# A change to a kernel

A Trainium2 kernel in Tile. Each change is traced through the code before it is run; then its result is given, and at the end why.

## The inputs

From the reference program:

~~~python
D_MODEL = 2048
BATCH = 1
SEQ = 256
DEPTH = 2
GRID_W = 64
CTX_LEN = 256
HEAD_DIM = 128
GDN_HEADS = 8
NA_HEADS = 8
GDN_WIDTH = GDN_HEADS * HEAD_DIM
NA_WIDTH = NA_HEADS * HEAD_DIM
GDN_CONV = 5
GDN_CHUNK = 64
NA_KH = 8
NA_KW = 16
SC_CONV = 3
FFN_HIDDEN = -(-8 * D_MODEL // (3 * 256)) * 256
ROPE_THETA = 10000.0
NORM_EPS = 1e-6
EVEN_SEGS = (GDN_WIDTH, GDN_WIDTH, NA_WIDTH, NA_WIDTH, 2 * GDN_HEADS, 2 * GDN_HEADS, GDN_WIDTH, NA_WIDTH, GDN_WIDTH)
N_CTX_SEGS = 6
kernel_name = 'hybrid_gdn_natten_shortconv_dit'
_drawn_inputs = setup_inputs
def setup_inputs(seed: int = 0) -> dict:
    key = jax.random.key(seed)
    ks = iter(jax.random.split(key, 32))
    n_even, n_odd = (DEPTH + 1) // 2, DEPTH // 2
    f32 = jnp.float32
    d = D_MODEL
    def normal(shape, scale):
        return jax.random.normal(next(ks), shape, f32) * scale
    def gain(shape):
        return 1.0 + normal(shape, 0.02)
    dt = jnp.exp(jax.random.uniform(next(ks), (n_even, 2, GDN_HEADS), f32,
                                    minval=math.log(1e-3), maxval=math.log(1e-1)))
    a_log = jnp.log(jax.random.uniform(next(ks), (n_even, 2, GDN_HEADS), f32, minval=1.0, maxval=16.0))
    mix_w = GDN_WIDTH + NA_WIDTH
    return {
        'x': normal((BATCH, SEQ, d), 1.0),
        'c': normal((BATCH, d), 1.0),
        'ctx': normal((BATCH, CTX_LEN, d), 1.0),
        'c_ctx': normal((d,), 1.0),
        'ada_w': normal((DEPTH, d, 6 * d), 0.5 * d ** -0.5),
        'ada_b': normal((DEPTH, 6 * d), 0.02),
        'norm_mix': gain((DEPTH, d)),
        'norm_ffn': gain((DEPTH, d)),
        'ffn_w_gate': normal((DEPTH, d, FFN_HIDDEN), d ** -0.5),
        'ffn_w_up': normal((DEPTH, d, FFN_HIDDEN), d ** -0.5),
        'ffn_w_down': normal((DEPTH, FFN_HIDDEN, d), FFN_HIDDEN ** -0.5),
        'final_norm': gain((d,)),
        'ev_w_in': normal((n_even, d, sum(EVEN_SEGS)), d ** -0.5),
        'ev_conv': normal((n_even, GDN_CONV, 3 * GDN_WIDTH), GDN_CONV ** -0.5),
        'ev_a_log': a_log,
        'ev_dt_bias': dt + jnp.log(-jnp.expm1(-dt)),
        'ev_gdn_norm': gain((n_even, HEAD_DIM)),
        'ev_rpb': normal((n_even, NA_HEADS, 2 * NA_KH - 1, 2 * NA_KW - 1), 0.1),
        'ev_w_out': normal((n_even, mix_w, d), mix_w ** -0.5),
        'od_w_in': normal((n_odd, d, 3 * d), d ** -0.5),
        'od_conv': normal((n_odd, SC_CONV, d), SC_CONV ** -0.5),
        'od_w_out': normal((n_odd, d, d), d ** -0.5),
    }
def setup_inputs(seed=0):
    import zlib
    import numpy as np
    out = dict(_drawn_inputs(seed))
    spreads = {}
    factors = {'norm_mix': 4.565,
     'norm_ffn': 7.271,
     'final_norm': 2.784,
     'ev_gdn_norm': 8.0,
     'ev_rpb': 8.0}
    for name, (base, spread) in spreads.items():
        noise = np.random.default_rng([zlib.crc32(name.encode()), seed]).standard_normal(out[name].shape)
        drawn = base * np.exp(spread * noise) if base else spread * noise
        out[name] = jnp.asarray(drawn.astype(out[name].dtype))
    for name, factor in factors.items():
        out[name] = (out[name] * factor).astype(out[name].dtype)
    return out
~~~

## The kernel

This version passes the check below. Parts that the changes do not touch are left out, as marked.

~~~python
import math
from contextlib import ExitStack
import numpy as np
import concourse.bass as bass
import concourse.tile as tile
from concourse import mybir
import concourse._compat as _compat
def _warn_once_fixed(msg, *args, **kwargs):
    kwargs.pop("level", None)
_compat.warn_once_per_call_stack = _warn_once_fixed
_compat.log.warn_once_per_call_stack = _warn_once_fixed
try:
    bass.log.warn_once_per_call_stack = _warn_once_fixed
except Exception:
    pass
F32 = mybir.dt.float32
F32R = mybir.dt.float32r
AF = mybir.ActivationFunctionType
OP = mybir.AluOpType
AX = mybir.AxisListType
D = 2048
KT = D // 128
FH = 5632
FK = FH // 128
EPS = 1e-6
HD = 128
RAW = 4
G2 = 4
XDT = 2
CV = 4
GH = 6
YO = (2, 0, 1, 3)
NPT = 1
P_INV = (30, 32, 82, 84)
AB = 6
AHEAD = 6
LAG = 3
LATER = 2
R_QB = 0.6
R_KB = 1.8
R_ZA = 1.5
R_WO = 2.0
NST = 3
TAIL = 2
HEAD = 2
PO = 96
PS0 = 255
PS1 = 160
PS = (PS0, PS1)
RAW2 = 6
SP2 = 4
C_KA, C_VA, C_KB, C_VB, C_AB, C_QA, C_QB, C_ZA = 0, 1024, 2048, 3072, 4096, 4128, 5152, 6176
CO = {}
_o = 0
for _n, _w in [("ident", 128), ("le", 128), ("ge", 128), ("gt", 128), ("lt", 128), ("ones", 128),
               ("cos", 128), ("sin", 128), ("band", 64), ("sel", 2), ("flip", 128), ("fold", 32), ("pick", 15)]:
    CO[_n] = (_o, _w)
    _o += _w
NCST = _o
def shape_constants():
# ... lines 61 to 63 left out
    def put(n, a):
        o, w = CO[n]
        t[:, o:o + w] = a
# ... lines 67 to 70 left out
    put("lt", p < f)
    put("ones", 1.0)
    inv = (np.float32(10000.0) ** (-np.arange(32, dtype=np.float32) / np.float32(32))).astype(np.float32)
    tok = np.arange(256)
# ... lines 75 to 89 left out
def body(tc, x, c, ctx, c_ctx, ada_w, ada_b, norm_mix, norm_ffn, ffn_w_gate, ffn_w_up, ffn_w_down,
# ... lines 91 to 93 left out
    PE, ACT, DVE, POOL, SP = nc.tensor, nc.scalar, nc.vector, nc.gpsimd, nc.sync
    PSUM = bass.MemoryType.PSUM
    Stack = ExitStack
    root = Stack()
    class Rows:
        def __init__(self, p):
            self.p = p
        def tile(self, shape, dtype, **kw):
            n = int(np.prod(shape[1:]))
            m = -(-n // 16) * 16
            if m == n:
                return self.p.tile(shape, dtype, **kw)
            t = self.p.tile([shape[0], m], dtype, **kw)[:, 0:n]
            if len(shape) == 2:
                return t
            names = "abcd"[:len(shape) - 1]
            return t.rearrange(f"p ({' '.join(names)}) -> p {' '.join(names)}", **dict(zip(names, shape[1:])))
    def pool(name, bufs=1, stack=root, **kw):
        if kw.get("space") is not bass.MemoryType.DRAM:
            kw.setdefault("reuse_waits", "tile")
        p = stack.enter_context(tc.tile_pool(name=name, bufs=bufs, **kw))
        return p if "space" in kw else Rows(p)
    cpool = pool("const")
    edge = pool("edge", side="right").p.tile([128, 120], F32, name="edge")
# ... lines 118 to 122 left out
    dram = pool("scratch", space=bass.MemoryType.DRAM)
    def mmt():
        return mm.tile([128, 512], F32, name="mm", tag="mm")
    small = [sm]
    def smt():
        small.append(small.pop(0))
        return small[0].tile([128, 512], F32, name="sm", tag="sm")
    flip = [0]
    def copy(dst, src):
        flip[0] ^= 1
        if flip[0]:
            ACT.activation(dst, src, AF.Copy)
        else:
            DVE.tensor_copy(dst, src)
    def acopy(dst, src):
        ACT.activation(dst, src, AF.Copy)
    def split(hi, lo, src, eng=None):
        ACT.activation(hi, src, AF.Copy)
        (eng or DVE).tensor_tensor(lo, src, hi, op=OP.subtract)
    cs = cpool.tile([128, NCST], F32, name="cs")
    def C(n):
        o, w = CO[n]
        return cs[:, o:o + w]
    ident = C("ident")
    pick = cpool.tile([128, 15], F32R, name="pick")
    ones = C("ones")
    def transpose(dst, src):
        n = src.shape[0]
        return PE.transpose(dst, src, ident[:n, :n])
    cT = cpool.tile([128, 32], F32, name="cT")
    vecT = cpool.tile([128, 112], F32, name="vecT")
    evcT = cpool.tile([128, 120], F32, name="evcT")
    sh0 = cpool.tile([128, KT, 2], F32, name="sh0")
    sc0 = cpool.tile([128, KT, 2], F32, name="sc0")
# ... lines 157 to 160 left out
    for l_, s_ in ((0, 3), (1, 0), (1, 3)):
        shc[l_, s_] = cpool.tile([128, KT], F32, name=f"sh{l_}{s_}")
        scc[l_, s_] = cpool.tile([128, KT], F32, name=f"sc{l_}{s_}")
    gcol[0, 2] = cpool.tile([128, KT], F32, name="g02")
    for l_, s_ in ((0, 2), (0, 5), (1, 2), (1, 5)):
        row_d[l_, s_] = dram.tile([16, 128], F32, name=f"row{l_}{s_}")
    def rstd(pool_, ss, shape, n, mean, tag):
        v = pool_.tile(shape, F32, name=tag + "v", tag=tag + "v", bufs=1)
        s = pool_.tile(shape, F32, name=tag + "s", tag=tag + "s", bufs=1)
        r = pool_.tile(shape, F32, name=tag + "r", tag=tag + "r", bufs=2)
        DVE.tensor_scalar(v, ss, 1.0 / mean, EPS, op0=OP.mult, op1=OP.add)
        ACT.activation(s, v, AF.Sqrt)
        DVE.reciprocal(r, s)
        DVE.tensor_tensor(s, r, r, op=OP.mult)
        DVE.scalar_tensor_tensor(s, s, -0.5, v, op0=OP.mult, op1=OP.mult)
        DVE.scalar_tensor_tensor(r, s, 1.5, r, op0=OP.add, op1=OP.mult)
        return r
    def load_w(segs, k0, nk):
        W = sum(s[2] for s in segs)
        raw = wp["pool"].tile([128, nk, W], F32, name="raw", tag="raw", bufs=wp["raw"])
        o = 0
        for ap, c0, w in segs:
            SP.dma_start(raw[:, :, o:o + w], ap.rearrange("(k p) n -> p k n", p=128)[:, k0:k0 + nk, c0:c0 + w])
            o += w
        return raw.rearrange("p k n -> p (k n)")
    last_lo = [None]
    def split_w(raw, behind=None):
        hi = wp["pool"].tile([128, 1024], F32R, name="whi", tag="whi", bufs=wp["split"])
        lo = wp["pool"].tile([128, 1024], F32R, name="wlo", tag="wlo", bufs=wp["split"])
        with Stack() as order:
            for ins in behind or ():
                order.enter_context(tc.issue_after(ins.ins))
            acopy(hi, raw)
            last_lo[0] = DVE.tensor_tensor(lo, raw, hi, op=OP.subtract).ins
        return hi, lo
    def w_steps(segs, ks, behind=None):
        W = sum(s[2] for s in segs)
        nk = 1024 // W
        for g in range(0, len(ks), nk):
            assert ks[g + nk - 1] == ks[g] + nk - 1
            hi, lo = split_w(load_w(segs, ks[g], nk), behind if g // nk in (2, 3) else None)
            for j in range(nk):
                yield ks[g] + j, hi[:, j * W:(j + 1) * W], lo[:, j * W:(j + 1) * W]
    last_mm = [None]
# ... lines 205 to 217 left out
    def tm_stream(segs, ks, lhs, toks, evac, normed=None):
        head = HEAD if normed else 1
        W = sum(s[2] for s in segs)
        nb = W // 512
        ps = [[None] * nb for _ in toks]
        for i, group in grouped(((k, (hi, lo) + lhs(k)) for k, hi, lo in w_steps(segs, ks, normed)), len(ks), head):
            last = i == len(ks) - 1
            if not last:
                for ti, t in enumerate(toks if group else ()):
                    for g, (hi, lo, lh, ll) in enumerate(group):
                        first = i < head and g == 0
                        a, b = lh(t), ll(t)
                        for n in range(nb):
                            if first:
                                ps[ti][n] = mmt()
                            PE.matmul(ps[ti][n], a, hi[:, n * 512:(n + 1) * 512], start=first, stop=False)
                            PE.matmul(ps[ti][n], a, lo[:, n * 512:(n + 1) * 512], start=False, stop=False)
                        for n in range(nb):
                            last_mm[0] = PE.matmul(ps[ti][n], b, hi[:, n * 512:(n + 1) * 512], start=False, stop=False).ins
            else:
                for ti, t in enumerate(toks):
                    for n in range(nb):
                        for hi, lo, lh, ll in group:
                            c_ = slice(n * 512, (n + 1) * 512)
                            PE.matmul(ps[ti][n], lh(t), hi[:, c_], start=False, stop=False)
                            PE.matmul(ps[ti][n], lh(t), lo[:, c_], start=False, stop=False)
                            PE.matmul(ps[ti][n], ll(t), hi[:, c_], start=False, stop=hi is group[-1][0])
                        evac(ti, n, ps[ti][n])
            yield
    def fm_stream(segs, ks, ws, evac, bank=None):
        nf = sum(s[2] for s in segs) // 128
        ps = [None] * nf
        for i, group in grouped(((k, (k, hi, lo)) for k, hi, lo in w_steps(segs, ks)), len(ks)):
            for f in range(nf):
                if i == 0:
                    ps[f] = (bank or mmt)()
                for g, (k, hi, lo) in enumerate(group):
                    a, b = hi[:, f * 128:(f + 1) * 128], lo[:, f * 128:(f + 1) * 128]
                    if i == 0:
                        PE.matmul(ps[f][:, 0:len(ws) * 256], a, h0[:, 0:len(ws) * 256], start=True, stop=False)
                    for j, (wt, mv) in enumerate(((a, h_hi), (a, h_lo), (b, h_hi))):
                        for n, w in enumerate(ws):
                            if j or i:
                                last_mm[0] = PE.matmul(ps[f][:, n * 256:(n + 1) * 256], wt, mv(w, k), start=False,
                                                       stop=i == len(ks) - 1 and g == len(group) - 1 and j == 2 and w == ws[-1]).ins
                if i == len(ks) - 1:
                    evac(f, ps[f])
            yield
    def ada_done(l, seg, kind, gamma, fs_, p):
        if kind == "sc":
            DVE.scalar_tensor_tensor(scc[l, seg - 1][:, fs_], p, 1.0, gamma[:, fs_], op0=OP.add, op1=OP.mult)
        else:
            DVE.tensor_copy((shc if kind == "sh" else gcol)[l, seg][:, fs_], p)
    closing = []
    def ada_job(pool_, l, seg, kind, gamma=None):
        wr = ada_w[l].rearrange("(k p) n -> p k n", p=128)
        def close(acc, blk):
            fs_ = slice(blk * 8, (blk + 1) * 8)
            at = pool_.tile([128, 32, 32], F32, name="accT", tag="accT", bufs=1)
            ar = pool_.tile([128, 8, 4], F32, name="accR", tag="accR", bufs=1)
            DVE.transpose(at.rearrange("p b r -> p (b r)"), acc)
            for _ in range(LATER):
                yield
            DVE.tensor_reduce(ar.rearrange("p k b -> p (k b)"), at, axis=AX.X, op=OP.add)
            for _ in range(LATER):
                yield
            p = smt()
            for b in range(4):
                PE.matmul(p[b * 32:b * 32 + 32, 0:8], C("fold"), ar[:, :, b], start=True, stop=True)
            if kind == "row":
                gc = pool_.tile([128, 8], F32, name="gcol8", tag="gcol8", bufs=1)
                acopy(gc, p[:, 0:8])
                pc = smt()
                transpose(pc[0:8, 0:128], gc)
                g = pool_.tile([16, 128], F32, name="grow", tag="grow", bufs=1)[0:8]
                acopy(g, pc[0:8, 0:128])
                ACT.dma_start(row_d[l, seg][fs_], g)
            else:
                ada_done(l, seg, kind, gamma, fs_, p[:, 0:8])
        for blk in range(2):
            c0 = seg * D + blk * 1024
            acc = pool_.tile([128, 1024], F32, name="acc", tag="acc", bufs=1)
            POOL.memset(acc, 0.0)
            SP.dma_start(acc[0:1, :], ada_b[l:l + 1, c0:c0 + 1024])
            for k in range(KT):
                raw = pool_.tile([128, 1024], F32, name="araw", tag="araw", bufs=2)
# ... lines 304 to 310 left out
    def ada_close():
        for _ in closing[0]:
            yield
    def ada_mixer(pool_, parts):
        wr = ada_w[0].rearrange("(k p) n -> p k n", p=128)
        blocks = [(seg, kind, gamma, b) for seg, kind, gamma in parts for b in range(4)]
        accs, raws = {}, {}
        def load(i):
            n, k = divmod(i, KT)
            if n >= len(blocks):
                return
            seg, b = blocks[n][0], blocks[n][3]
            c0 = seg * D + b * 512
            if not k:
                acc = accs[n] = pool_.tile([128, 512], F32, name="acc", tag="acc", bufs=2)
                POOL.memset(acc, 0.0)
                SP.dma_start(acc[0:1, :], ada_b[0:1, c0:c0 + 512])
            raws[i] = pool_.tile([128, 512], F32, name="araw", tag="araw", bufs=AB)
            SP.dma_start(raws[i], wr[:, k, c0:c0 + 512])
        def total(i):
            n, k = divmod(i, KT)
            with tc.issue_after(last_lo[0]):
                DVE.scalar_tensor_tensor(accs[n], raws.pop(i), cT[:, k:k + 1], accs[n], op0=OP.mult, op1=OP.add)
        def close(n):
            seg, kind, gamma, b = blocks[n]
            acc = accs.pop(n)
            p = smt()
            for f in range(4):
                PE.matmul(p[:, f:f + 1], acc[:, f * 128:(f + 1) * 128], ones[:, 0:1], start=True, stop=True)
            ada_done(0, seg, kind, gamma, slice(b * 4, b * 4 + 4), p[:, 0:4])
            if kind == "row" and b == 3:
                p = smt()
                transpose(p[0:16, 0:128], gcol[0, seg])
                g = pool_.tile([16, 128], F32, name="grow", tag="araw", bufs=AB)
                DVE.tensor_copy(g, p[0:16, 0:128])
                SP.dma_start(row_d[0, seg], g)
        for i in range(AHEAD):
            load(i)
        N = len(blocks) * KT
        for i in range(N + LAG):
            if i < N:
                total(i)
                load(i + AHEAD)
            if i >= KT + LAG - 1 and (i - LAG + 1) % KT == 0:
                close((i - LAG + 1) // KT - 1)
            yield
    def load_row(l, seg):
        r = rpool.tile([128, D], F32, name="row", tag="row", bufs=1)
        src = row_d[l, seg]
        ACT.dma_start(r, bass.AP(tensor=src.tensor, offset=src.offset, ap=[[0, 128], [1, D]]))
        return r
    class Pump:
        def __init__(self, jobs, steps, total):
            self.it = (s for j in jobs for s in j)
            self.rate = total / max(steps, 1)
            self.due = 0.0
            self.done = False
        def __call__(self, n=1):
            self.due += self.rate * n
            while self.due >= 1.0 and not self.done:
                self.due -= 1.0
                try:
                    next(self.it)
                except StopIteration:
                    self.done = True
        def finish(self):
            for _ in self.it:
                pass
            self.done = True
    later = []
    def defer(f, *args):
        later.append((f, args))
    def flush():
        while later:
            f, args = later.pop(0)
            f(*args)
    plan = []
    steps = [0]
    def drive(stream, pump=None, n=1, every=1, counts=False):
        for i, _ in enumerate(stream):
            steps[0] += counts
            while counts and plan and plan[0][0] <= steps[0]:
                plan.pop(0)[1]()
            if later and i % every == every - 1:
                f, args = later.pop(0)
                f(*args)
            if pump:
                pump(n)
    hlstk, hcstk = Stack(), Stack()
    hlp = pool("h_lat", stack=hlstk)
    hcp = pool("h_ctx", stack=hcstk)
    h0 = hlp.tile([128, 512], F32R, name="h0")
    hs_hi = (hlp.tile([128, KT - 1, 256], F32R, name="hlhi"), hcp.tile([128, KT - 1, 256], F32R, name="hchi"))
    hs_lo = (hlp.tile([128, KT, 256], F32R, name="hllo"), hcp.tile([128, KT, 256], F32R, name="hclo"))
    def h_hi(w, k):
        return hs_hi[w][:, k - 1, :] if k else h0[:, w * 256:(w + 1) * 256]
    def h_lo(w, k):
        return hs_lo[w][:, k, :]
    gdp = pool("gd", bufs=2, stack=hlstk, space=PSUM)
    def gdt():
        return gdp.tile([128, 512], F32, name="gd", tag="gd")
    st = Stack()
    sp = pool("start", stack=st, side="right")
    crow = sp.tile([32, 128], F32, name="crow")
    SP.dma_start(crow[0:16, :], c.rearrange("o (k p) -> (o k) p", p=128))
    SP.dma_start(crow[16:32, :], c_ctx.rearrange("(k p) -> k p", p=128))
    SP.dma_start(cs[:, 0:128], cst[:, 0:128])
    csil = sp.tile([32, 128], F32, name="csil")
# ... lines 419 to 422 left out
    cT2 = sp.tile([128, KT, 32], F32, name="cT2")
    POOL.memset(cT2, 0.0)
    DVE.tensor_copy(cT2[:, :, 0:2], p[:, 0:32].rearrange("p (w k) -> p k w", w=2))
    xn = sp.tile([128, 4, D], F32, name="xn")
    vrow = sp.tile([112, 128], F32, name="vrow")
    erow = sp.tile([120, 128], F32, name="erow")
# ... lines 429 to 431 left out
    brow = sp.tile([32, 128], F32, name="brow")
    bT = sp.tile([128, 32], F32, name="bT")
# ... lines 434 to 439 left out
    wv = ev_w_in[0]
    ks = list(range(KT))
    def lhsh(k):
        return (lambda t: h_hi(t // 2, k)[:, (t % 2) * 128:(t % 2) * 128 + 128],
                lambda t: h_lo(t // 2, k)[:, (t % 2) * 128:(t % 2) * 128 + 128])
    def start_block(b):
        pr = smt()
        for g in range(0, KT, 4):
            raw = sp.tile([128, 4, 2, 256], F32, name="araw0", tag="araw0", bufs=4)
            for s in range(2):
                SP.dma_start(raw[:, :, s, :], adr[:, g:g + 4, s, b * 256:(b + 1) * 256])
            for j in range(4):
                PE.matmul(pr[32 * j:32 * j + 32, :], cT2[:, g + j, :], raw[:, j].rearrange("p s n -> p (s n)"),
                          start=g == 0, stop=g == KT - 4)
        return pr
    def start_tokens(b, pr, beside):
        mrow = sp.tile([128, 512], F32, name="mrow", tag="mrow", bufs=2)
# ... lines 457 to 470 left out
        for k in range(2 * b, 2 * b + 2):
# ... lines 472 to 474 left out
            for w in range(2):
                m = sp.tile([128, 256], F32, name="modt", tag="modt", bufs=4)
# ... lines 477 to 480 left out
    def token_stats():
# ... lines 482 to 484 left out
        ss = sp.tile([128, 4], F32, name="ss")
        junk = sp.tile([128, D], F32, name="junk")
# ... lines 487 to 501 left out
    alog = epool.tile([128, 16], F32, name="alog")
    dtb = epool.tile([128, 16], F32, name="dtb")
    gnb = epool.tile([128, 128], F32, name="gnb")
    scale = HD ** -0.5
    kd = dram.tile([128, 4, 8, 128], F32, name="kd")
    vd_ = dram.tile([128, 4, 8, 128], F32, name="vd_")
    kTd = dram.tile([128, 2, 8, 256], F32, name="kTd")
    qTd = dram.tile([128, 8, 256], F32, name="qTd")
    cosT, sinT = C("cos"), C("sin")
    def hslice(d_, t0, n, q):
        return d_[:, t0:t0 + n, q * 4:q * 4 + 4, :].rearrange("p t h e -> p t (h e)")
    def conv_silu(x_, seqs, ft):
        o = kvp.tile([128, 512], F32, name="cv", tag="cv", bufs=CV)[:, 0:seqs * 256]
        ov = o.rearrange("p (s t) -> p s t", s=seqs)
        xv = x_.rearrange("p (s t) -> p s t", s=seqs)
        def tap(i):
            return evcT[:, i * 24 + ft:i * 24 + ft + 1]
# ... lines 519 to 525 left out
    def head_evac(n, q, c0, done, sums):
        st_ = {}
        def f(i_, p):
            st_[i_] = kvp.tile([128, 512], F32, name="hst", tag="hst", bufs=6)[:, 0:n * 128]
            copy(st_[i_], p[:, 0:n * 128])
            if i_ < 3:
                return
            out_t = gw.tile([128, 4, 4, 128], F32, name="hq", tag="xdT", bufs=XDT)
            ss = kvp.tile([128, 4, 4], F32, name="hss", tag="hss", bufs=2) if sums else None
            cvs = {}
            def front(i):
                cvs[i] = conv_silu(st_[i], n // 2, c0 + q * 4 + i)
            def back(i):
                pt = smt()
                for t in range(n):
                    ins = transpose(pt[:, t * 128:(t + 1) * 128], cvs[i][:, t * 128:(t + 1) * 128])
                    if not t:
                        tc.keep_in_program_order(ins)
                acopy(out_t[:, 0:n, i, :], pt[:, 0:n * 128].rearrange("p (t e) -> p t e", t=n))
                if sums:
                    sq = kvp.tile([128, 128], F32, name="sq", tag="sq", bufs=1)
                    for t in range(n):
                        ACT.activation(sq, out_t[:, t, i, :], AF.Square, accum_out=ss[:, t, i:i + 1])
            for g_, i in ((front, 0), (front, 1), (front, 2), (back, 0), (front, 3), (back, 1), (None, 0), (back, 2), (back, 3)):
                if g_:
                    defer(g_, i)
                else:
                    defer(lambda: None)
            defer(done, out_t, ss)
        return f
    def normalise(xt, n, rs_):
        for t in range(n):
# ... lines 558 to 560 left out
            if t < 2:
# ... lines 562 to 564 left out
                r = kvp.tile([128, 2, 4, 64], F32, name="rope", tag="rope", bufs=1)
# ... lines 566 to 571 left out
    def to_features(dst, src, pst):
        for g in range(2):
            pt = pst()
            for i in range(2):
                for t in range(2):
                    transpose(pt[:, i * 256 + t * 128:i * 256 + (t + 1) * 128], src[:, t, g * 2 + i, :])
            copy(dst[:, g * 2:g * 2 + 2, :], pt.rearrange("p (i e) -> p i e", i=2))
    def ka_evac(q):
        def done(kt, ss):
            normalise(kt, 4, rstd(kvp, ss, [128, 4, 4], 16, 1.0, "rk"))
            SP.dma_start(hslice(kd, 0, 4, q), kt.rearrange("p t h e -> p t (h e)"))
        return head_evac(4, q, 0, done, True)
    def va_evac(q):
        def done(vt, ss):
            SP.dma_start(hslice(vd_, 0, 4, q), vt.rearrange("p t h e -> p t (h e)"))
        return head_evac(4, q, 8, done, False)
    def qa_evac(q):
        def done(qt, ss):
            rq = rstd(kvp, ss[:, 0:2], [128, 2, 4], 8, 1.0, "rq")
            DVE.tensor_scalar(rq, rq, scale, None, op0=OP.mult)
            normalise(qt, 2, rq)
            for g in range(2):
                qf = kvp.tile([128, 2, 256], F32, name="qf", tag="cv", bufs=CV)
                pt = smt()
                for i in range(2):
                    for t in range(2):
                        transpose(pt[:, i * 256 + t * 128:i * 256 + (t + 1) * 128], qt[:, t, g * 2 + i, :])
                copy(qf, pt.rearrange("p (i e) -> p i e", i=2))
                SP.dma_start(qTd[:, q * 4 + g * 2:q * 4 + g * 2 + 2, :], qf)
        return head_evac(2, q, 16, done, True)
    sums = start_block(0)
    token_stats()
    ka = [ka_evac(q) for q in range(2)]
    s0 = fm_stream([(wv, C_KA, 512)], ks, [0, 1], ka[0])
    s1 = fm_stream([(wv, C_KA + 512, 256)], ks, [0, 1], ka[1], gdt)
    def in_turn(*streams):
        while True:
            for s_ in streams:
                next(s_)
                yield
    both = in_turn(s0, s1)
    for b in range(8):
        start_tokens(b, sums, both if b else iter(()))
        if b < 7:
            sums = start_block(b + 1)
    st.close()
    rstk = Stack()
    adap = pool("ada", stack=rstk, side="right")
    gw = pool("gdn", stack=rstk, side="right")
    kvs = Stack()
    kvp = pool("kv", stack=kvs, side="right")
    ACT.dma_start(gnb, ev_gdn_norm[0:1, :].to_broadcast([128, 128]))
    ACT.dma_start(alog, ev_a_log.rearrange("o d h -> o (d h)").to_broadcast([128, 16]))
# ... lines 625 to 627 left out
    pump = Pump([ada_mixer(adap, [(2, "row", None), (3, "sh", None), (4, "sc", g_ffn[0])])], 1, 1)
    drive(fm_stream([(wv, C_KA + 768, 256)], ks, [0, 1], lambda f, p: ka[1](f + 2, p)), every=2)
    abstk = Stack()
    abp = pool("ab", stack=abstk)
    abr = gw.tile([128, KT, 32], F32, name="abr", tag="m2", bufs=G2)
    abw = gw.tile([128, KT, 64], F32R, name="abw", tag="ktok", bufs=1)
    ACT.dma_start(abr, wv.rearrange("(k p) n -> p k n", p=128)[:, :, C_AB:C_AB + 32])
    split(abw[:, :, 0:32], abw[:, :, 32:64], abr)
    pw = smt()
    for w in range(2):
        o = pw[:, w * 256:(w + 1) * 256]
        for k in ks:
            if k:
                PE.matmul(o[0:32], abw[:, k, 0:32], h_lo(w, k), start=False, stop=False)
            PE.matmul(o[0:64], abw[:, k, :], h_hi(w, k), start=k == 0, stop=k == KT - 1)
            if not k:
                PE.matmul(o[0:32], abw[:, k, 0:32], h_lo(w, k), start=False, stop=False)
    abs_ = gw.tile([64, 512], F32, name="abs", tag="m2", bufs=G2)
    acopy(abs_, pw[0:64, :])
    pab = smt()
    for t in range(4):
        PE.matmul(pab[:, t * 32:(t + 1) * 32], abs_[:, t * 128:(t + 1) * 128], C("fold")[0:64, :], start=True, stop=True)
    gsh = [128, 2, 4, 8]
    g_t = epool.tile(gsh, F32, name="g_t")
    beta = epool.tile(gsh, F32, name="beta")
    eg = epool.tile([128, 3, 2, 4, 8], F32, name="eg")
    negegc = epool.tile(gsh, F32, name="negegc")
    brest = epool.tile(gsh, F32, name="brest")
    epool.tile([128, 48], F32, name="pad_e")
    def gates():
        w = abp
        ab = w.tile([128, 4, 2, 2, 8], F32, name="ab")
        DVE.tensor_copy(ab, pab[:, 0:128].rearrange("p (t s d h) -> p t s d h", t=4, s=2, d=2))
        av = w.tile(gsh, F32, name="av")
        u = w.tile(gsh, F32, name="gu")
        z = w.tile(gsh, F32, name="gz")
        t2 = w.tile(gsh, F32, name="gt2")
        ea = w.tile([128, 16], F32, name="ea")
# ... lines 666 to 700 left out
    state = gw.tile([128, 2, 8, 128], F32, name="state")
    def g4(name, tag, bufs=1):
        return gw.tile([128, 1024], F32, name=name, tag=tag, bufs=bufs)
    def g2(name, bufs=G2):
        return gw.tile([128, 4, 128], F32, name=name, tag="m2", bufs=bufs)
    def decay(d, tt, q):
        gm = g2("gm")
        DVE.tensor_tensor(gm, C(("gt", "lt")[d])[:, None, :].to_broadcast([128, 4, 128]),
                          g_t[:, d, tt, q * 4:q * 4 + 4, None].to_broadcast([128, 4, 128]), op=OP.mult)
        pD = gdt()
        for i in range(4):
            PE.matmul(pD[:, i * 128:(i + 1) * 128], gm[:, i, :], C(("le", "ge")[d]), start=True, stop=True)
        em = g2("em")
        ACT.activation(em, pD.rearrange("p (i e) -> p i e", i=4), AF.Exp)
        return em
    def load_tok(tag, d_, t0, q):
        t = g4(tag, tag).rearrange("p (t h e) -> p t h e", t=2, h=4)
        SP.dma_start(t.rearrange("p t h e -> p t (h e)"), hslice(d_, t0, 2, q))
        return t
    def load_feat(tag, src, pool_=None, bufs=1):
        t = (pool_ or gw).tile([128, 1024], F32, name=tag, tag=tag, bufs=bufs).rearrange("p (h t) -> p h t", h=4)
        SP.dma_start(t, src)
        return t
    def chunk_matrices(seq):
        t0 = 2 * seq
        n64 = gw.tile([128, 16, 64], F32, name="n64", tag="n64", bufs=1)
        n32 = gw.tile([128, 16, 32], F32, name="n32", tag="n32", bufs=1)
        dgs = g4("dgs", "diag").rearrange("p (n c) -> p n c", n=32)
        for q in range(2):
# ... lines 730 to 733 left out
            if not seq:
                qT = load_feat("qT", qTd[:, q * 4:q * 4 + 4, :], lg, 1)
                ATs.append(lg.tile([128, 16, 128], F32, name="AT", tag="AT", bufs=2))
            for ti in range(2):
                tok = slice(ti * 128, ti * 128 + 128)
                nt = gw.tile([128, 2, 4, 128], F32, name="nt", tag="lsol", bufs=1)
# ... lines 740 to 767 left out
        nd64 = dram.tile([128, 16, 64], F32, name="nd64", tag="nd64", bufs=2)
        nd32 = dram.tile([128, 16, 32], F32, name="nd32", tag="nd32", bufs=2)
        SP.dma_start(nd64, n64)
        SP.dma_start(nd32, n32)
        dl = dram.tile([4, 32, 32, 32], F32, name="dl", tag="dl", bufs=2)
# ... lines 773 to 788 left out
        dz = dram.tile([2, 4, 2, 2, 8, 1024], F32, name="dz", tag="dz", bufs=2)
# ... lines 790 to 794 left out
    def load_offdiag(parts):
        n64 = gw.tile([128, 16, 64], F32, name="n64", tag="n64", bufs=1)
        n32 = gw.tile([128, 16, 32], F32, name="n32", tag="n32", bufs=1)
        SP.dma_start(n64, parts[0])
        SP.dma_start(n32, parts[1])
        return n64, n32
    def load_diag(dz, q):
        xd = g4("xd", "kT" if q else "diag").rearrange("p (n c) -> p n c", n=16)
        xdT = gw.tile([128, 16, 128], F32, name="xdT", tag="xdT", bufs=XDT)
        POOL.memset(xd, 0.0)
        POOL.memset(xdT, 0.0)
        for b in range(4):
            s_ = slice(b * 32, b * 32 + 32)
            c_ = slice((b % 2) * 32, (b % 2) * 32 + 32)
            for v, m_ in ((0, xd[s_, :, c_]), (1, xdT[s_, :, s_])):
                SP.dma_start(m_, dz[v, b, q].rearrange("d t (r c) -> r (d t) c", r=32))
        return xd, xdT
    def inverses(off, diag, q):
        n64, n32 = (t[:, q * 8:q * 8 + 8, :] for t in off)
        xd, xdT = diag
        for w, nn in ((32, n32), (64, n64)):
            pairs = [(d, 2 * pr + d, 2 * pr + 1 - d) for d in range(2) for pr in range(64 // w)]
            def blk(b):
                return slice(b * w, (b + 1) * w)
            def xc(b):
                return slice((b * w) % 64, (b * w) % 64 + w)
            Y = g2("Y").rearrange("p i e -> p (i e)")[:, 0:8 * w].rearrange("p (n c) -> p n c", n=8)
# ... lines 822 to 847 left out
    def scan(q, seq, xdT, AT=None, qT=None, kT=None, o_t=None):
        hs = [q * 4 + i for i in range(4)]
        if kT is None:
            kT = load_feat("kT", kTd[:, seq, q * 4:q * 4 + 4, :])
        ktok = load_tok("ktok", kd, 2 * seq, q)
        vtok = load_tok("vtok", vd_, 2 * seq, q)
        visited = set()
        for step in range(2):
            for d in range(2):
# ... lines 857 to 861 left out
                if not zero:
# ... lines 863 to 865 left out
                    R = g2("R")
# ... lines 867 to 918 left out
    lgs = Stack()
# ... lines 920 to 923 left out
    def latent_quad(q, xdT, AT):
        qT = load_feat("qT", qTd[:, q * 4:q * 4 + 4, :], lg, 1)
        kT = load_feat("kT", kTd[:, 0, q * 4:q * 4 + 4, :])
        o_t = lgo.tile([128, 2, 4, 128], F32, name="o_t", tag="o_t", bufs=2)
        scan(q, 0, xdT, AT, qT, kT, o_t)
        return o_t
    def latent_out(q, o_t):
        sso = gw.tile([128, 2, 4], F32, name="sso", tag="sso", bufs=1)
# ... lines 932 to 940 left out
        for g in range(2):
            pt = gdt()
            for i in range(2):
                for t in range(2):
                    transpose(pt[:, i * 256 + t * 128:i * 256 + (t + 1) * 128], o_t[:, t, g * 2 + i, :])
            split(yhi[q][:, g * 2:g * 2 + 2, :], ylo[q][:, g * 2:g * 2 + 2, :], pt.rearrange("p (i e) -> p i e", i=2))
    xdTs = []
    off = load_offdiag(parts)
    diag = [load_diag(parts[2], q) for q in range(2)]
    def first_inverse():
        xdTs.append(inverses(off, diag[0], 0))
    def second_inverse():
        nonlocal parts, off, diag
        xdTs.append(inverses(off, diag[1], 1))
        parts = chunk_matrices(0)
        for q in range(2):
            scan(q, 1, xdTs[q])
        xdTs.clear()
        off = load_offdiag(parts)
        diag = [load_diag(parts[2], q) for q in range(2)]
    def latents():
        xdTs.append(inverses(off, diag[1], 1))
        o_ts.extend(latent_quad(q, xdTs[q], ATs[q]) for q in range(2))
    o_ts = []
    plan += [(P_INV[0], first_inverse), (P_INV[1], second_inverse), (P_INV[2], first_inverse), (P_INV[3], latents)]
    kb_d = dram.tile([128, 8, 512], F32, name="kb_d")
    vb_d = dram.tile([128, 4, 1024], F32, name="vb_d")
    qb_d = dram.tile([128, 8, 256], F32, name="qb_d")
    def stage(dst, n, by=None):
        def f(i, *p):
            st_ = nsp.tile([128, 512], F32, name="nst", tag="nst", bufs=NST)[:, 0:n]
            if by is None:
                copy(st_, p[-1][:, 0:n])
            else:
                ACT.activation(st_, p[-1][:, 0:n], AF.Copy, scale=by)
            SP.dma_start(dst(i), st_)
        return f
    for q in range(2):
        drive(fm_stream([(wv, C_QB + q * 512, 512)], ks, [0], stage(lambda f: qb_d[:, q * 4 + f, :], 256, scale)), pump, R_QB, counts=True)
    for q in range(2):
        drive(fm_stream([(wv, C_KB + q * 512, 512)], ks, [0, 1], stage(lambda f: kb_d[:, q * 4 + f, :], 512)), pump, R_KB, counts=True)
        drive(tm_stream([(wv, C_VB + q * 512, 512)], ks, lhsh, [0, 1, 2, 3],
                        stage(lambda t: vb_d[:, t, q * 512:(q + 1) * 512], 512)), pump, R_KB, counts=True)
    lga.close()
    yp = pool("y", stack=lgs, side="right")
    gw.tile([128, 48], F32, name="pad_g")
    yhi, ylo = [], []
    for g in range(3):
        for l_, n_, tag in ((yhi, "yhi", "diag"), (ylo, "ylo", "lsol")):
            l_.append(gw.tile([128, 4, 256], F32R, name=n_, tag=tag, bufs=1) if g == 2 else
                      yp.tile([128, 4, 256], F32R, name=f"{n_}{g}"))
    hcstk.close()
    nastk = Stack()
    nap = pool("na", stack=nastk)
    yp = pool("y_na", stack=lgs, side="right")
    for l_, n_ in ((yhi, "yhi3"), (ylo, "ylo3")):
        l_.append(yp.tile([128, 4, 256], F32R, name=n_))
    bandf = C("band")
    turn = [0]
    def nat(h):
        turn[0] ^= 1
        return gdt() if h >= GH and turn[0] else smt()
    def na_scores(h):
        kb = nap.tile([128, 512], F32, name="kb", tag="kb", bufs=2)
        qb = nap.tile([128, 256], F32, name="qb", tag="qb", bufs=2)
        bq = nap.tile([128, 6, 64], F32, name="bq", tag="bq", bufs=3)
# ... lines 1007 to 1014 left out
        for t in range(2):
            p = nat(h)
            PE.matmul(p, qb[:, t * 128:(t + 1) * 128], kb, start=True, stop=False)
            PE.matmul(p[:, 0:256], C("flip"), bq[:, 2 - 2 * t:6 - 2 * t, :].rearrange("p s c -> p (s c)"),
                      start=False, stop=True)
            s = nap.tile([128, 512], F32, name="s", tag="s", bufs=4)
            m = nap.tile([128, 1], F32, name="m", tag="m", bufs=4)
            DVE.tensor_reduce(m, p, axis=AX.X, op=OP.max, negate=True)
            l = nap.tile([128, 1], F32, name="l", tag="l", bufs=4)
            ACT.activation(s, p, AF.Exp, bias=m, accum_out=l)
            DVE.reciprocal(l, l)
            DVE.tensor_scalar(s, s, l, None, op0=OP.mult)
            out_.append(s)
        return out_
    def na_values(h, ss):
        vb = nap.tile([128, 4, 128], F32, name="vb", tag="vb", bufs=2)
        SP.dma_start(vb, vb_d[:, :, h * 128:(h + 1) * 128])
        PT = nap.tile([128, 4, 256], F32, name="PT", tag="PT", bufs=NPT)
# ... lines 1033 to 1038 left out
        for j in range(4):
            PE.matmul(po[:, 0:256], vb[:, j, :], PT[:, j, :], start=j == 0, stop=j == 3)
        split(yhi[2 + h // 4][:, h % 4, :], ylo[2 + h // 4][:, h % 4, :], po[:, 0:256])
    zts, zq = [], {}
    def za_evac(ti, n, p):
        if n:
            o = nsp.tile([128, 512], F32, name="zst", tag="nst", bufs=NST)
        else:
            if not ti:
                zts.append(gw.tile([128, 2, 512], F32, name="zst", tag="n64", bufs=1))
            o = zts[0][:, ti, :]
        zq[ti, n] = o
        ACT.activation(o, p, AF.Silu)
        ov = o.rearrange("p (h e) -> p h e", h=4)
        DVE.tensor_tensor(ov, ov, gnb[:, None, :].to_broadcast([128, 4, 128]), op=OP.mult)
# ... lines 1054 to 1067 left out
    xs = rpool.tile([128, 2, D], F32, name="xs")
    rpool.tile([128, 80], F32, name="pad_r")
    ssx = rpool.tile([128, 2, 4], F32, name="ssx")
    ss2 = rpool.tile([128, 2], F32, name="ss2")
    jk = rpool.tile([128, 512], F32, name="jk")
    sqt = rpool.tile([128, 1], F32, name="sqt")
    def resid_evac(row, c0, gain=None):
        if c0:
            ACT.activation(sqt, ssx[:, 1, 1:2], AF.Sqrt)
        def f(ti, n, p):
            col = slice(c0 + n * 512, c0 + (n + 1) * 512)
            v = xs[:, ti, col]
            tmp = rpool.tile([128, 512], F32, name="rtmp", tag="rtmp", bufs=2)
            DVE.tensor_tensor(tmp, p, row[:, col], op=OP.mult)
            DVE.tensor_tensor(v, tmp, v, op=OP.add)
            ACT.activation(jk, v, AF.Square, accum_out=ssx[:, ti, col.start // 512:col.start // 512 + 1])
            if gain is not None:
                DVE.tensor_tensor(v, v, gain[:, col], op=OP.mult)
        return f
    def norm_row(t):
        DVE.tensor_reduce(ss2[:, t:t + 1], ssx[:, t, :], axis=AX.X, op=OP.add)
        return rstd(rpool, ss2[:, t:t + 1], [128, 1], 1, D, f"nx{t}")
    def norm_h(hi, lo, sc_, sh_):
# ... lines 1091 to 1093 left out
        for n in range(4):
            ks_ = slice(n * 4, n * 4 + 4)
            for t in range(2):
                if not n:
                    r[t] = norm_row(t)
                xt_ = pool_.tile([128, 512], F32, name="xc", tag="xc", bufs=4)
# ... lines 1100 to 1103 left out
                m = pool_.tile([128, 4, 128], F32, name="modt", tag="modt", bufs=2)
# ... lines 1105 to 1115 left out
    def split_on_the_fly(pool_, src):
        def f(k):
            hi = pool_.tile([128, 256], F32R, name="ahi", tag="ahi", bufs=3)
            lo = pool_.tile([128, 256], F32R, name="alo", tag="alo", bufs=3)
            s = src(k)
            if len(s.shape) == 3:
                split(hi.rearrange("p (t e) -> p t e", t=2), lo.rearrange("p (t e) -> p t e", t=2), s)
            else:
                split(hi, lo, s)
            return lambda t: hi[:, t * 128:(t + 1) * 128], lambda t: lo[:, t * 128:(t + 1) * 128]
        return f
    def lhso(k):
        g, i = k // 4, k % 4
        return lambda t: yhi[g][:, i, t * 128:(t + 1) * 128], lambda t: ylo[g][:, i, t * 128:(t + 1) * 128]
    KO = [k for g in YO for k in range(g * 4, g * 4 + 4)]
    row = []
    def late_loads():
        for t in range(2):
            ACT.dma_start(xs[:, t, :], x[0, t * 128:(t + 1) * 128, :])
        row.append(load_row(0, 2))
    def late_evac(c0):
        f = []
        def g(*a):
            if not f:
                f.append(resid_evac(row[0], c0))
            f[0](*a)
        return g
# ... lines 1143 to 1150 left out
    def ffn(l, jobs_fn, n_jobs):
        fs = Stack()
        hp = pool(f"ffn_h{l}", stack=fs)
        hi = hp.tile([128, KT, 256], F32R, name="fhi", tag="fhi", bufs=1)
        lo = hp.tile([128, KT, 256], F32R, name="flo")
        normed = norm_h(hi, lo, scc[l, 3], shc[l, 3])
        ap_ = pool(f"ffn_a{l}", stack=fs)
        ap_.tile([128, 80], F32, name="pad_a")
# ... lines 1159 to 1161 left out
        prodT = pp.tile([128, FK, 256], F32, name="prodT")
        def lhs(k):
            return lambda t: hi[:, k, t * 128:(t + 1) * 128], lambda t: lo[:, k, t * 128:(t + 1) * 128]
        def finish(prod, w, c0):
            for f in range(0, w // 128, 2):
                p = smt()
                for kk in range(2):
                    for t in range(2):
                        transpose(p[:, kk * 256 + t * 128:kk * 256 + (t + 1) * 128],
                                  prod[:, t, (f + kk) * 128:(f + kk + 1) * 128])
                acopy(prodT[:, c0 // 128 + f:c0 // 128 + f + 2, :], p.rearrange("p (k t) -> p k t", k=2))
        for c0 in range(0, 5120, 1024):
            sg = pp.tile([128, 2, 1024], F32, name="sg", tag="sg", bufs=1)
            def ge(ti, n, p):
                ACT.activation(sg[:, ti, n * 512:(n + 1) * 512], p, AF.Silu)
            def ue(ti, n, p):
                v = sg[:, ti, n * 512:(n + 1) * 512]
                DVE.tensor_tensor(v, p, v, op=OP.mult)
# ... lines 1180 to 1182 left out
        sg = pp.tile([128, 2, 1024], F32, name="sg", tag="sg", bufs=1)
        def le(ti, n, p):
            v = sg[:, ti, 0:512]
            if n == 0:
                ACT.activation(v, p, AF.Silu)
            else:
                DVE.tensor_tensor(v, p, v, op=OP.mult)
# ... lines 1190 to 1194 left out
        if l:
            fn = hp.tile([128, D], F32, name="fn", tag="fhi", bufs=1)
# ... lines 1197 to 1205 left out
    dhi = dp.tile([128, KT, 256], F32R, name="dhi")
    dlo = dp.tile([128, KT, 256], F32R, name="dlo")
    zhi = dp.tile([128, KT, 256], F32R, name="zhi")
    zlo = dp.tile([128, KT, 256], F32R, name="zlo")
    up = [dp.tile([128, 384], F32, name=f"upad{i}")[:, 0:258] for i in range(2)]
# ... lines 1211 to 1215 left out
    def lhs1(k):
        return lambda t: dhi[:, k, t * 128:(t + 1) * 128], lambda t: dlo[:, k, t * 128:(t + 1) * 128]
    ow = vecT[:, 64:112]
    for half in range(2):
        c0 = half * 1024
        u_t = dp.tile([128, 2, 1024], F32, name="u_t", tag="u_t", bufs=1)
        b_t = dp.tile([128, 2, 1024], F32, name="b_t", tag="b_t", bufs=1)
        def ce(ti, n, p):
            acopy(u_t[:, ti, n * 512:(n + 1) * 512], p)
        def ve(ti, n, p):
            v = u_t[:, ti, n * 512:(n + 1) * 512]
            DVE.tensor_tensor(v, p, v, op=OP.mult)
        def be(ti, n, p):
            acopy(b_t[:, ti, n * 512:(n + 1) * 512], p)
# ... lines 1230 to 1232 left out
        for f in range(8):
# ... lines 1234 to 1240 left out
            cv = dp.tile([128, 256], F32, name="ocv", tag="ocv", bufs=2)
# ... lines 1242 to 1248 left out
    def lhsz(k):
        return lambda t: zhi[:, k, t * 128:(t + 1) * 128], lambda t: zlo[:, k, t * 128:(t + 1) * 128]
# ... lines 1251 to 1266 left out
_INS = ['x', 'c', 'ctx', 'c_ctx', 'ada_w', 'ada_b', 'norm_mix', 'norm_ffn', 'ffn_w_gate', 'ffn_w_up',
        'ffn_w_down', 'final_norm', 'ev_w_in', 'ev_conv', 'ev_a_log', 'ev_dt_bias', 'ev_gdn_norm', 'ev_rpb',
        'ev_w_out', 'od_w_in', 'od_conv', 'od_w_out']
def kernel(**inputs):
# ... lines 1271 to 1274 left out
    def give(name, a):
        a = np.ascontiguousarray(a)
        arrays[f"in_{name}_dram"] = a
        args.append(nc.dram_tensor(f"in_{name}_dram", a.shape, mybir.dt.from_np(a.dtype), kind="ExternalInput").ap())
# ... lines 1279 to 1281 left out
    args.append(nc.dram_tensor("out_0_dram", (1, 256, D), F32, kind="ExternalOutput").ap())
# ... lines 1283 to 1287 left out
~~~

## The check

Each version is built for the chip and then run in the instruction-level simulator with its race detector on. The run must end, and the outputs must be finite and agree with the reference within bounds. A version can fail by a data race, a semaphore race, a deadlock, NaN or inf, wrong values, a read of memory that it has not written, or a refusal by the build. The simulator fills memory that was never written with NaN and refuses most reads of bytes that still belong to an earlier tile. Tile gives a tile its slot at its first write; tiles of one tag take their slots in the order in which the code first writes them, while other ready work may be reordered; a deadlock over slots is found when the kernel is built.

## Change 1, to the kernel above

~~~diff
--- before.py
+++ after.py
@@ -253,13 +253,10 @@
                     ps[f] = (bank or mmt)()
                 for g, (k, hi, lo) in enumerate(group):
                     a, b = hi[:, f * 128:(f + 1) * 128], lo[:, f * 128:(f + 1) * 128]
-                    if i == 0:
-                        PE.matmul(ps[f][:, 0:len(ws) * 256], a, h0[:, 0:len(ws) * 256], start=True, stop=False)
-                    for j, (wt, mv) in enumerate(((a, h_hi), (a, h_lo), (b, h_hi))):
-                        for n, w in enumerate(ws):
-                            if j or i:
-                                last_mm[0] = PE.matmul(ps[f][:, n * 256:(n + 1) * 256], wt, mv(w, k), start=False,
-                                                       stop=i == len(ks) - 1 and g == len(group) - 1 and j == 2 and w == ws[-1]).ins
+                    for j, (wt, mv) in enumerate(((a, 0), (a, 1), (b, 0))):
+                        o = ps[f][:, 0:len(ws) * 256].rearrange("p (w t) -> p w t", w=len(ws))
+                        last_mm[0] = PE.matmul(o, wt, hs[:, 0:len(ws), mv, k, :], start=i == 0 and g == 0 and j == 0,
+                                               stop=i == len(ks) - 1 and g == len(group) - 1 and j == 2).ins
                 if i == len(ks) - 1:
                     evac(f, ps[f])
             yield
@@ -396,16 +393,12 @@
                 f(*args)
             if pump:
                 pump(n)
-    hlstk, hcstk = Stack(), Stack()
-    hlp = pool("h_lat", stack=hlstk)
-    hcp = pool("h_ctx", stack=hcstk)
-    h0 = hlp.tile([128, 512], F32R, name="h0")
-    hs_hi = (hlp.tile([128, KT - 1, 256], F32R, name="hlhi"), hcp.tile([128, KT - 1, 256], F32R, name="hchi"))
-    hs_lo = (hlp.tile([128, KT, 256], F32R, name="hllo"), hcp.tile([128, KT, 256], F32R, name="hclo"))
+    hstk, hlstk = Stack(), Stack()
+    hs = pool("h", stack=hstk).tile([128, 2, 2, KT, 256], F32R, name="hs")
     def h_hi(w, k):
-        return hs_hi[w][:, k - 1, :] if k else h0[:, w * 256:(w + 1) * 256]
+        return hs[:, w, 0, k, :]
     def h_lo(w, k):
-        return hs_lo[w][:, k, :]
+        return hs[:, w, 1, k, :]
     gdp = pool("gd", bufs=2, stack=hlstk, space=PSUM)
     def gdt():
         return gdp.tile([128, 512], F32, name="gd", tag="gd")
@@ -634,14 +627,13 @@
     ACT.dma_start(abr, wv.rearrange("(k p) n -> p k n", p=128)[:, :, C_AB:C_AB + 32])
     split(abw[:, :, 0:32], abw[:, :, 32:64], abr)
     pw = smt()
-    for w in range(2):
-        o = pw[:, w * 256:(w + 1) * 256]
-        for k in ks:
-            if k:
-                PE.matmul(o[0:32], abw[:, k, 0:32], h_lo(w, k), start=False, stop=False)
-            PE.matmul(o[0:64], abw[:, k, :], h_hi(w, k), start=k == 0, stop=k == KT - 1)
-            if not k:
-                PE.matmul(o[0:32], abw[:, k, 0:32], h_lo(w, k), start=False, stop=False)
+    pwv = pw.rearrange("p (w t) -> p w t", w=2)
+    for k in ks:
+        if k:
+            PE.matmul(pwv[0:32], abw[:, k, 0:32], hs[:, :, 1, k, :], start=False, stop=False)
+        PE.matmul(pwv[0:64], abw[:, k, :], hs[:, :, 0, k, :], start=k == 0, stop=k == KT - 1)
+        if not k:
+            PE.matmul(pwv[0:32], abw[:, k, 0:32], hs[:, :, 1, k, :], start=False, stop=False)
     abs_ = gw.tile([64, 512], F32, name="abs", tag="m2", bufs=G2)
     acopy(abs_, pw[0:64, :])
     pab = smt()
@@ -989,7 +981,10 @@
         for l_, n_, tag in ((yhi, "yhi", "diag"), (ylo, "ylo", "lsol")):
             l_.append(gw.tile([128, 4, 256], F32R, name=n_, tag=tag, bufs=1) if g == 2 else
                       yp.tile([128, 4, 256], F32R, name=f"{n_}{g}"))
-    hcstk.close()
+    hstk.close()
+    hs = pool("h2", stack=hlstk).tile([128, 2 * KT * 256 + 128], F32R, name="hs2")
+    acopy(hs[:, 2 * KT * 256:], ones)
+    hs = hs[:, 0:2 * KT * 256].rearrange("p (w s k t) -> p w s k t", w=1, s=2, k=KT)
     nastk = Stack()
     nap = pool("na", stack=nastk)
     yp = pool("y_na", stack=lgs, side="right")
~~~

### Trace

1. The hunks, in order.
- Hunk 1, `fm_stream`: the separate first matmul on `h0` and the loop over `w` are replaced by one matmul per `(g, j)`. The moving operand is `hs[:, 0:len(ws), mv, k, :]` and the output is `ps[f]` viewed as `p w t`. It touches PSUM tags `mm` and `gd`, and the `start` and `stop` flags.
- Hunk 2: pools `h_lat` and `h_ctx` with tiles `h0`, `hlhi`, `hchi`, `hllo`, `hclo` become one tile `hs` of shape [128, 2, 2, 16, 256] in pool `h` on a new stack `hstk`. `h_hi` and `h_lo` now index `hs`. `gdp` stays on `hlstk`.
- Hunk 3: the `pw` matmuls cover both `w` at once through `pwv`, in one `sm` bank.
- Hunk 4: `hcstk.close()` becomes `hstk.close()`. A new tile `hs2` of [128, 8320] is taken from pool `h2` on `hlstk`, its last 128 columns are written from `ones`, and the name `hs` is rebound to its first 8192 columns.

2. Hunk 1, flags and shapes. With `ws = [0, 1]` the output is `ps[f][:, 0:512]` as [128, 2, 256], which is 512 fp32, one 2 KiB bank. The moving operand is [128, 2, 256] with a step between the two `w` of 2 × 16 × 256 = 8192 elements. Does that step fit? The Trainium skill, "SBUF — State Buffer", says a step of 32768 elements fails the 16-bit field, and that later dims step along the same partition. 8192 is below that bound and inside the row of 16384 elements, so the operand is legal. First trip: `i == 0`, `g == 0`, `j == 0` has `start=True` over all 512 columns, and `j = 1, 2` add `a·h_lo` and `b·h_hi`. A middle trip adds three products per `k`. The last trip sets `stop` on `j == 2` of the last group member. The old code issued `start=True` for each member of the group at `i == 0`, on `h0`, so that group can only have held `k = 0`. The sums are the same three products per `k` as before. `grouped` is left out. With `ws = [0]` (the `C_QB` streams) the slice `0:1` picks `w = 0`, 256 columns, as `h0[:, 0:256]` did.

3. Hunk 2, space. Old: `h0` 2048 B, two hi tiles of 15 × 256 × 4 = 15360 B, two lo tiles of 16384 B, total 2048 + 30720 + 32768 = 65536 B per partition. New: 2 × 2 × 16 × 256 × 4 = 65536 B. The totals are equal up to hunk 4. The writers of `h` are presumably in `start_tokens`, whose lines are partly left out. The diff removes `h0`, `hs_hi` and `hs_lo` and touches no writer, so a writer reaches the bytes through `h_hi` and `h_lo`, which map `(w, 0, k)` and `(w, 1, k)` to the slices that hunks 1 and 3 read.

4. Pool order. `gdp` is opened on `hlstk` after pool `h`, but it is a PSUM pool and `h` is SBUF. The old `hcstk.close()` also closed an SBUF pool while `gdp` stayed open. At the new `hstk.close()`, `h` is closed at the point where `h_ctx` was. Pool `h2` then opens before `nap`, so `na` sits above it as it sat above `h_lat`. `hs2` takes 8320 × 4 = 33280 B, against the old `h_lat` of 2048 + 15360 + 16384 = 33792 B, which is 512 B less. No space refusal follows from the printed sizes.

5. Hunk 3. `pwv[0:64]` is [64, 2, 256], 512 columns in one bank. At `k = 0` the matmul on `abw[:, 0, :]` has `start=True` and writes quadrants 0 and 1 over all columns. The Trainium skill, "PSUM — Partial Sum Buffer", says such a matmul clears the bits of the bank on the quadrants it writes and then sets those of its own columns. The following `pwv[0:32]` matmul with `start=False` therefore adds. At `k = 8` both matmuls add. At `k = 15` the 32-row matmul comes first and the 64-row one carries `stop`. One group now uses the bank where two did, and `acopy(abs_, pw[0:64, :])` reads only written rows. This hunk is sound.

6. Hunk 4, the one write. `acopy(hs[:, 2 * KT * 256:], ones)` writes columns 8192 to 8319 on ACT, from F32 `ones` to F32R, the same kind of write as `split` makes into F32R `hi`. This is the first write of `hs2` and gives it its slot. The next line keeps only columns 0 to 8191 under the name `hs`. Who writes those? No line in the hunk does: nothing copies the `w = 0` half of the old tile, and that tile's pool was closed one line earlier. The old code kept the latent half alive in `h_lat` on `hlstk` and dropped only `h_ctx`.

7. Is `h` read after this point? `h_hi` and `h_lo` look up `hs` in `body` when they are called, so every later call to `lhsh` returns slices of `hs2`. Six of the eight segments are consumed by printed or earlier streams: `C_KA`, `C_AB`, `C_QB`, `C_KB` and `C_VB` are printed, and `va_evac` and `qa_evac` store `vd_` and `qTd`, which the scans load before this point. `C_ZA` has not appeared. `za_evac(ti, n, p)` is defined after hunk 4, has the signature of a `tm_stream` evacuation, and applies `Silu` and `gnb`, the gate that needs `h` times the `C_ZA` columns. The call that drives it lies in the lines left out after `za_evac`. The printed lines show that the change itself provides a `w=1` view with `s=2, k=KT`, the layout `lhsh` indexes for tokens 0 and 1, and that `R_ZA` exists for that stream. For `k = 0, t = 0`, `lh(0)` is `hs2` columns 0 to 127 and `ll(0)` is columns 4096 to 4223. For `k = 15, t = 1`, `lh(1)` is columns 3968 to 4095 and `ll(1)` is 8064 to 8191. All of these lie below 8192.

8. What those bytes hold. `hs2` is placed in space freed by pool `h`, which `start_tokens` filled. If it lands at the same base, columns 0 to 8191 coincide with `hs[:, 0]` of the old tile, since `w` is the outermost free dim, and the values would be the right ones. They were still written under the old tile. The simulator refuses most reads of bytes that belong to an earlier tile, so the first PE matmul with `lh(0)` as stationary operand is likely refused before any NaN or wrong value can form.

9. Remaining places. The write of `ones` into columns 8192 onward overlaps old `w = 1` bytes last read by the `C_VB` matmuls; the pool is made with `reuse_waits="tile"`, which orders reuse of a released tile's space. No semaphore or slot count changes in any hunk.

10. Weighing. Hunks 1 to 3 keep the sums, banks and space. Hunk 4 leaves 8192 columns of `hs2` with no writer and a later reader in the gate stream, on every schedule. A build refusal over pool closing order or the strided moving operand is possible but has no support in the printed lines. The forecast is a failure at the first gate matmul, as a read of bytes that still belong to the old `hs`.

Verdict before the run: it reads memory that it has not written, or goes out of bounds (chance of passing: 6 in 100).

### Result

The version read memory that it had not written, or went out of bounds.

~~~text
RuntimeError: Attempt to read data for sbuf tensor hs2_6764 (id: 822) accessed memory that's potentially conflicting with
  - hs_97 (line 105, 
~~~

## Trying a fix

Steps 6 to 8 found it: `hs2_6764` is the unwritten latent view, and `hs_97` is the old tile whose bytes it reads. The message is cut after `line 105,`. The repair carries both latent parts into `hs2`; a DRAM passage needs no second large tile.

~~~diff
--- before.py
+++ after.py
@@ -982,7 +982,17 @@
             l_.append(gw.tile([128, 4, 256], F32R, name=n_, tag=tag, bufs=1) if g == 2 else
                       yp.tile([128, 4, 256], F32R, name=f"{n_}{g}"))
+    hl_d = dram.tile([128, KT, 512], F32, name="hl_d")
+    for j in range(KT):
+        s_, k_ = divmod(2 * j, KT)
+        hv = nsp.tile([128, 512], F32, name="nst", tag="nst", bufs=NST)
+        acopy(hv.rearrange("p (k t) -> p k t", k=2), hs[:, 0, s_, k_:k_ + 2, :])
+        SP.dma_start(hl_d[:, j, :], hv)
     hstk.close()
     hs = pool("h2", stack=hlstk).tile([128, 2 * KT * 256 + 128], F32R, name="hs2")
     acopy(hs[:, 2 * KT * 256:], ones)
+    for j in range(KT):
+        hv = nsp.tile([128, 512], F32, name="nst", tag="nst", bufs=NST)
+        SP.dma_start(hv, hl_d[:, j, :])
+        acopy(hs[:, j * 512:(j + 1) * 512], hv)
     hs = hs[:, 0:2 * KT * 256].rearrange("p (w s k t) -> p w s k t", w=1, s=2, k=KT)
     nastk = Stack()
~~~

Sixteen pieces of 512 columns cover all 8192 latent columns in the order that the new view reads. The `nst` slots are reused, so SBUF totals stay unchanged, and every save precedes every load in tag order. Both copies keep values already rounded to F32R. The left-out pool lifetimes and a numerical or race fault that the refused read hid remain risks, but the operations follow patterns the kernel already uses. Chance of passing: 82 in 100.

The patched version passed the check.

The run confirms that giving all 8192 latent columns a writer under `hs2` cures the refused read; the patched version was not run on a chip. The merged matmuls and the single tile `hs` remain. Given up is keeping the latent half in place: it now makes a round trip through `hl_d`, and the `C_ZA` stream, likely the reader, has to wait for the reload. The write of `ones` stays, though nothing printed reads it.

## Why change 1 failed

The rule comes from the check: most reads of bytes that still belong to an earlier tile are refused, whatever value they hold. The original kernel was protected because `hcstk.close()` released only `h_ctx`, while `h_lat` stayed on `hlstk`.

On a chip the effect is unclear. If `hs2` starts exactly where `hs` did, columns 0 to 8191 are the `w = 0` half and the values would be right; at another offset they would be wrong. The address is not printed (not run).

The trace in hindsight. The forecast was right, and steps 6 to 8 decided it. One count is false. Step 7 says "Six of the eight segments are consumed" but lists five printed segments plus those of `va_evac` and `qa_evac`, so seven, leaving `C_ZA` alone. Step 7's reader and step 8's "first PE matmul with `lh(0)`" rested on left-out lines and stay likely, since the message names no instruction. Steps 2 and 3 leaned on the unseen `grouped` and `start_tokens`. Step 9 states the overlap with the old `w = 1` bytes as a fact, but it depends on where `hs2` starts, and the address is not printed. The first run reached the simulator, which settles step 10's doubt over a build refusal. The patched version keeps hunks 1 to 3 unaltered and passed, which agrees with steps 2, 3 and 5, though no run tested one of these hunks alone.

To carry over. When a change closes a pool and rebinds a name to a fresh tile in order to keep part of the old data, list the columns written under the new tile and compare them with every later read through that name. Data left at the same address by the released tile does not count as written.
